# A change to a kernel

A Trainium2 kernel in raw Bass. Each change is traced through the code before it is run; then its result is given, and at the end why.

## The inputs

From the reference program:

~~~python
D_MODEL = 1024
BATCH = 1
SEQ = 1024
DEPTH = 1
N_FOX_HEADS = 8
FOX_HEAD_DIM = 64
FOX_WIDTH = N_FOX_HEADS * FOX_HEAD_DIM
N_DIFF_HEADS = 4
DIFF_QK_DIM = 64
DIFF_V_DIM = 2 * DIFF_QK_DIM
DIFF_QK_WIDTH = N_DIFF_HEADS * 2 * DIFF_QK_DIM
DIFF_WIDTH = N_DIFF_HEADS * DIFF_V_DIM
MIX_WIDTH = FOX_WIDTH + DIFF_WIDTH
IN_SIZES = (FOX_WIDTH, FOX_WIDTH, FOX_WIDTH, N_FOX_HEADS,
            DIFF_QK_WIDTH, DIFF_QK_WIDTH, DIFF_WIDTH)
IN_WIDTH = sum(IN_SIZES)
IN_SPLITS = tuple(int(v) for v in np.cumsum(IN_SIZES)[:-1])
ROPE_THETA = 500000.0
ROPE_DIM = DIFF_QK_DIM // 4
D_FF = 2816
FFN_RESIDUAL_WEIGHT = 0.5
Q_BLOCK = 128
RMS_EPS = 1e-6
DEPTH_2 = 2
CHUNK = 64
N_META = 16
EPS = 1e-6
N_EVEN = (DEPTH_2 + 1) // 2
N_ODD = DEPTH_2 // 2
CONV_W = 4
LRU_WIDTH = D_MODEL
LRU_BLOCKS = 4
LRU_BLOCK = LRU_WIDTH // LRU_BLOCKS
RG_LRU_C = 8.0
SSD_WIDTH = D_MODEL
SSD_HEAD_DIM = 64
SSD_HEADS = SSD_WIDTH // SSD_HEAD_DIM
SSD_GROUPS = 2
SSD_HPG = SSD_HEADS // SSD_GROUPS
def setup_inputs(seed=0):
    out = dict(first_inputs(seed))
    for name, value in second_inputs(seed + 1).items():
        if name != "x":
            out[name + "_2"] = value
    return out
def setup_inputs(seed=0):
    import zlib
    import numpy as np
    out = dict(_drawn_inputs(seed))
    spreads = {}
    factors = {'ffn1_post_g': 3.858,
     'mix_post_g': 3.456,
     'fox_forget_b': 8.0,
     'diff_lambda_q1': 8.0,
     'diff_subln_g': 4.391,
     'ffn2_pre_g': 5.502,
     'ffn2_post_g': 7.944,
     'lru_b_a_2': 8.0,
     'lru_b_x_2': 5.633,
     'ssd_d_2': 4.597,
     'ssd_norm_2': 2.852,
     'odd_norm_2': 3.24}
    for name, (base, spread) in spreads.items():
        noise = np.random.default_rng([zlib.crc32(name.encode()), seed]).standard_normal(out[name].shape)
        drawn = base * np.exp(spread * noise) if base else spread * noise
        out[name] = __import__('jax').numpy.asarray(drawn.astype(out[name].dtype))
    for name, factor in factors.items():
        out[name] = (out[name] * factor).astype(out[name].dtype)
    return out
~~~

## The kernel

This version passes the check below. Parts that the changes do not touch are left out, as marked.

~~~python
import itertools
import math
import concourse.bass as bass
from concourse import mybir
import numpy as np
D = 1024
T1 = 1024
META = 16
T2 = T1 + META
TK = 9 * 128
EPS = 1e-6
NEG = -1e30
# ... lines 13 to 19 left out
PASS = ("", "'", "''")
# ... lines 21 to 48 left out
UNIT_AT = {name: n for n, name in enumerate(UNITS)}
# ... lines 50 to 68 left out
    def up(self, key, by=1):
        self.n += by
        assert key not in self.vals
        self.vals[key] = self.n
        return self.h, by
# ... lines 74 to 78 left out
        self.freed, self.squares, self.steps = {}, {}, {}
# ... lines 80 to 84 left out
    def up(self, name, key, by=1):
        return self[name].up(key, by)
# ... lines 87 to 100 left out
        self.x, self.S, self.K = x, S, K
        self.seen, self.banks, self.held = {}, {}, {}
        self.nlate = self.nw = 0
    def wait_ge(self, name, key):
        sig = self.S[name]
        v = sig.val(key)
        if self.seen.get(name, 0) < v:
            self.seen[name] = v
            self.x.wait_ge(sig.h, v)
    def bank(self, b):
        for name, key in self.banks.get(b, ()):
            self.wait_ge(name, key)
class Buffers:
    def __init__(self, nc, ctx):
        self.nc = nc
        base = 16512
        at = self.at
# ... lines 118 to 139 left out
        f0 = o
        self.fxh, self.fxl = at("fxh", [8, T1], F32R, x0), at("fxl", [8, T1], F32R, x0 + 32768)
        self.rs1 = at("rs1", [512], F32, x0 + 65536)
        self.lam, self.lams = at("mlam", [256], F32, x0 + 65536), at("lams", [8], F32, f0 + 74752)
        self.acc = at("acc", [8, T1], F32, f0)
        self.fwh = [at(f"fwh{i}", [512], F32R, w0 + 4096 * i) for i in range(6)]
        self.fwl = [at(f"fwl{i}", [512], F32R, w0 + 4096 * i + 2048) for i in range(6)]
        f1 = f0 + 1024
# ... lines 148 to 155 left out
        self.fyh, self.fyl = at("fyh", [8, T1], F32, x0), at("fyl", [8, T1], F32, x0 + 32768)
# ... lines 157 to 185 left out
        self.lxin = [at("lxin0", [T2 + 8], F32, f0 + 33280), at("lxin1", [T2 + 8], F32, f0 + 70720)]
        self.lu = [at(f"lu{i}", [T2], F32, f0 + 37472 + 4160 * i) for i in range(2)]
        self.lb = [at(f"lb{i}", [T2], F32, f0 + 45792 + 4160 * i) for i in range(4)]
        self.lsm = at("lsm", [64], F32, f0 + 62432)
        self.lz = [at(f"lz{i}", [352], F32, f0 + 62688 + 1408 * i) for i in range(2)]
        self.lg = at("lg", [T2], F32, f0 + 66560)
        self.ldec, self.ltmp = at("ldec", [16], F32, f0 + 74784), at("ltmp", [64], F32, f0 + 74496)
# ... lines 193 to 199 stand in the diff
        self.sbc = at("sbc", [4, T2], F32, f0 + 36864)
        self.sbt = at("sbt", [9, 256], F32, f0 + 53504)
        self.sdt = at("sdt", [9, 16], F32, f0 + 62720)
        self.sxin = [at("sxin0", [T2 + 8], F32, f0 + 63296), at("sxin1", [T2 + 8], F32, r0)]
        self.scv = [at("scv0", [T2], F32, f0 + 67488), at("scv1", [T2], F32, r0 + 4192)]
        self.sz = [at(f"sz{i}", [352], F32, r0 + 8352 + 1408 * i) for i in range(2)]
# ... lines 206 to 270 left out
    def at(self, name, shape, dt, off):
        return self.nc.alloc_sbuf_tensor_at(name, [128] + shape, dt, offset=off)
# ... lines 273 to 275 left out
    def m(self, name):
        if name in MATS2:
            i = MATS2.index(name)
            return self.mat2[:, i * 128:(i + 1) * 128]
        i = MATS.index(name)
        return self.mat[:, i * 128:(i + 1) * 128]
    def bank(self, b, n=512, p0=0, p1=128):
        return self.ps[p0:p1, b * 512:b * 512 + n]
# ... lines 284 to 292 left out
    S, K = sp.S, sp.K
# ... lines 294 to 304 left out
def act_units(act, i):
    S, K = act.S, act.K
    while act.nw <= min(i, NUNITS - 1):
        n = act.nw
        act.wait_ge(f"ld_w{n % 2}", n)
        if n >= 3:
            act.wait_ge(*S.unit_free(n - 3))
        for name, key in ring_gates(S, n):
            act.wait_ge(name, key)
        act.x.activation(K.whi[n % 3][:, :], K.raw[n % 2][:, :], ACT.Copy).then_inc(*S.up("w_hi", n))
        act.nw += 1
def pool_units(pool, i):
    S, K = pool.S, pool.K
    while pool.nw <= min(i, NUNITS - 1):
        n = pool.nw
        pool.wait_ge("w_hi", n)
        pool.x.tensor_tensor(K.wlo[n % 3][:, :], K.raw[n % 2][:, :], K.whi[n % 3][:, :],
                             ALU.subtract).then_inc(*S.up("w_lo", n))
        pool.nw += 1
# ... lines 324 to 332 left out
def pe_product(pe, out, K, part, key, wait=None):
    S = pe.S
    for k in range(K):
        wh, wl, xh, xl = part(k)
        if wait is not None:
            wait(k)
        pe.x.matmul(out, wh, xh, start=k == 0, stop=False)
        pe.x.matmul(out, wl, xh, start=False, stop=False)
        last = pe.x.matmul(out, wh, xl, start=False, stop=k == K - 1)
        if k == K - 1:
            last.then_inc(*S.up("pe_group", key))
def eight(K, wh, wl, c0, c1):
    def part(k):
        o = k * 128
        return wh[:, o:o + 128], wl[:, o:o + 128], K.xh[:, k, c0:c1], K.xl[:, k, c0:c1]
    return part
def dve_rsqrt(dve, K, tag, st, p, n, dim, factor):
    S = dve.S
    R, V = K.t[2 + 2 * p][:, 0:n], K.t[5][:, 0:n]
# ... lines 352 to 355 left out
    dve.x.tensor_scalar(V, K.bank(2 + p, n), 1.0 / dim, EPS, ALU.mult, ALU.add).then_inc(*S.up("dve_var", (tag, st)))
    dve.wait_ge("act_rs", (tag, st))
    dve.x.tensor_tensor(V, R, V, ALU.mult).then_inc(*S.up("dve_rs", (tag, st, 0)))
    dve.wait_ge("dve_rs", (tag, st, 0))
    dve.x.scalar_tensor_tensor(V, V, -0.5 * factor, R, ALU.mult, ALU.mult).then_inc(*S.up("dve_rs", (tag, st, 1)))
    dve.wait_ge("dve_rs", (tag, st, 1))
    dve.x.scalar_tensor_tensor(R, V, 1.5 * factor, R, ALU.add, ALU.mult).then_inc(*S.up("dve_rs", (tag, st)))
class Late:
    def __init__(self, tag, c, pre, banks, dest, post=None, factor=1.0, ready=None, gates=(), xfree=(), back=None,
                 destfree=(), second=False, pairs=False):
        self.tag, self.c, self.pre, self.banks, self.dest = (tag, c), c, pre, banks, dest
        self.post, self.factor, self.ready, self.gates, self.xfree = post, factor, ready, gates, xfree
        self.back, self.destfree = back, destfree
        self.second, self.pairs = second, pairs
        self.head = not second
        if second:
            c0, c1 = self.cols = CHUNKS[c]
            self.acols = max(c0 - META, 0), c1 - META
        else:
            c0, c1 = self.acols = self.cols = HALVES[c]
# ... lines 376 to 382 left out
def mix_norms():
    return [Late("n2", c, "mix_pre_g", ((4, 5), (7, 3))[c], mixer_tiles, "ffn1_post_g", 0.5,
                 lambda k, c=c: acc_ready(1, k, c), [("pe_step", (1, STEP_AT["gate", 21, "M7"]))],
                 [("pe_step", (1, NSTEP - 1 if c else last_step("M7")))],
                 destfree=[("ft_lo", (1, NSTEP - 1))], pairs=True) for c in range(2)]
def out_norms():
    return [Late("n3", c, "ffn2_pre_g", (2 + c, (2, 4)[c]), side_tiles, "mix_post_g", 1.0,
                 lambda k, c=c: ("dve_out", (k, c)), [("pe_mix", ("mix", 95)), ("dve_mix", ("root", 7, 1))],
                 [("pe_group", ("out", 7, c))], "mix") for c in range(2)]
# ... lines 392 to 403 stand in the diff
    return V[:, 0:c1 - c0], R[:, 0:c1 - c0]
def rows_of(K, L, k):
    c0, c1 = L.cols
    return K.res[:, k, c0:c1] if L.second else K.res[:, k, META + c0:META + c1]
def high_of(K, L, k):
    c0, c1 = L.cols
    return (K.xh if L.second else K.fxh)[:, k, c0:c1]
def low_of(K, L, k):
    c0, c1 = L.cols
    return (K.xl if L.second else K.fxl)[:, k, c0:c1]
# ... lines 414 to 420 stand in the diff
    if L.post is None:
        e.wait_ge(f"ld_x{L.c}{k // 2}", 0)
    else:
        e.wait_ge("late_y", (L.tag, k))
def act_square(act, L, st, k):
    S, K = act.S, act.K
    q = act.nlate
    act.nlate += 1
    if st:
        rows_ready(act, L, k)
        src = rows_of(K, L, k)
    else:
        act.wait_ge(*L.ready(k))
        src = K.acc[:, k, L.acols[0]:L.acols[1]]
    n = L.cols[1] - L.cols[0] if st else L.acols[1] - L.acols[0]
# ... lines 436 to 444 stand in the diff
    q = pe.nlate
    pe.nlate += 1
    S.squares[L.tag, st, k] = q
    first = q
    if in_pair(L, st, k):
        if k % 2 == 0:
            return
        first = S.square_at((L.tag, st, k - 1))
        pe.wait_ge("late_add", q)
    b = L.banks[st]
    n = L.cols[1] - L.cols[0] if st else L.acols[1] - L.acols[0]
    pe.wait_ge("late_sq", q)
    begin = k == (1 if in_pair(L, st, k) else 0)
    if begin:
        pe.bank(b)
    pe.x.matmul(K.bank(b, n), K.m("ones"), square_tile(K, L, first)[:, 0:n], start=begin, stop=k == 7,
                skip_group_check=True).then_inc(*S.up("pe_late", q))
    S["pe_late"].vals[first] = S["pe_late"].n
    if k == 7:
        S["pe_late"].vals[(L.tag, st)] = S["pe_late"].n
        pe.banks[b] = [("late_root", (L.tag, st, "v"))]
def pool_pair(pool, L, k):
    S, K = pool.S, pool.K
    q, first = S.square_at((L.tag, 0, k)), S.square_at((L.tag, 0, k - 1))
    x = square_tile(K, L, first)[:, :]
    pool.wait_ge("late_sq", first)
    pool.wait_ge("late_sq", q)
    pool.x.tensor_tensor(x, x, square_tile(K, L, q)[:, :], ALU.add).then_inc(*S.up("late_add", q))
def dve_variance(dve, L, st):
    S, K = dve.S, dve.K
    V, R = norm_tiles(K, L, st)
# ... lines 476 to 483 stand in the diff
    if st and L.post is not None:
        act.wait_ge("late_y", (L.tag, 7))
    act.wait_ge("late_root", (L.tag, st, "v"))
    act.x.activation(R, V, ACT.Ln).then_inc(*S.up("late_rs", (L.tag, st, "ln")))
    act.wait_ge("late_rs", (L.tag, st, "ln"))
    act.x.activation(R, R, ACT.Exp, scale=-0.5).then_inc(*S.up("late_rs", (L.tag, st)))
def dve_root(dve, L, st):
    S, K = dve.S, dve.K
    V, R = norm_tiles(K, L, st)
    factor = 1.0 if st else L.factor
    dve.wait_ge("late_rs", (L.tag, st))
    dve.x.tensor_tensor(V, R, V, ALU.mult).then_inc(*S.up("late_root", (L.tag, st, 0)))
    dve.wait_ge("late_root", (L.tag, st, 0))
    dve.x.scalar_tensor_tensor(V, V, -0.5 * factor, R, ALU.mult, ALU.mult).then_inc(*S.up("late_root", (L.tag, st, 1)))
    dve.wait_ge("late_root", (L.tag, st, 1))
    if st == 0:
        dve.x.scalar_tensor_tensor(R, V, 1.5 * factor, R, ALU.add, ALU.mult).then_inc(*S.up("late_root", (L.tag, 0, "r")))
        return
    for g in L.destfree:
        dve.wait_ge(*g)
    pieces = L.dest(K, L.c)
    for i, (tile, o, n) in enumerate(pieces):
        key = (L.tag, 1, "r") if i == len(pieces) - 1 else (L.tag, 1, "r", i)
        dve.x.scalar_tensor_tensor(tile[:, 0:n], V[:, o:o + n], 1.5, R[:, o:o + n], ALU.add,
                                   ALU.mult).then_inc(*S.up("late_root", key))
def dve_apply(dve, L, k):
    S, K = dve.S, dve.K
    c0, c1 = L.acols
    f, y = K.acc[:, k, c0:c1], K.res[:, k, META + c0:META + c1]
    dve.wait_ge("late_root", (L.tag, 0, "r"))
    dve.x.scalar_tensor_tensor(f, f, K.v(L.post, k), norm_tiles(K, L, 0)[1], ALU.mult,
                               ALU.mult).then_inc(*S.up("late_a", (L.tag, k)))
    if L.back:
        dve.wait_ge(f"back{k}", L.back)
    dve.wait_ge("late_a", (L.tag, k))
    dve.x.tensor_tensor(y, y, f, ALU.add).then_inc(*S.up("late_y", (L.tag, k)))
def act_high(act, L, k):
    S, K = act.S, act.K
    rows_ready(act, L, k)
    for g in L.xfree:
        act.wait_ge(*g)
    act.x.activation(high_of(K, L, k), rows_of(K, L, k), ACT.Copy,
                     scale=K.v(L.pre, k)).then_inc(*S.up("late_hi", (L.tag, k)))
def dve_low(dve, L, k):
    S, K = dve.S, dve.K
    dve.wait_ge("late_hi", (L.tag, k))
    dve.x.scalar_tensor_tensor(low_of(K, L, k), rows_of(K, L, k), K.v(L.pre, k), high_of(K, L, k), ALU.mult,
                               ALU.subtract).then_inc(*S.up("late_lo", (L.tag, k)))
# ... lines 532 to 538 stand in the diff
    for L in norms:
        e.wait_ge("late_lo", (L.tag, 7))
        e.wait_ge("late_hi", (L.tag, 7))
        e.wait_ge("late_root", (L.tag, 1, "r"))
        e.wait_ge("pe_late", (L.tag, 1))
STD = 2
ORDER = ("M1", "M5", "M6", "M3", "M7", "M2", "M4")
KT = 11
# ... lines 547 to 561 left out
STEPS = _ffn_steps()
STEP_AT = {s: n for n, s in enumerate(STEPS)}
NSTEP = len(STEPS)
FIRST_GATE = 4 * STD
FIRST_DOWN = FIRST_GATE + 7 * (22 - STD)
def _down_loads(table):
    at, count = {}, 0
    for n in range(FIRST_DOWN, NSTEP):
        at[n] = list(range(count, count + len(table[STEPS[n][1]])))
# ... lines 571 to 575 left out
def last_step(m):
    return STEP_AT["down", m, KT - 1]
def ring(K, n):
# ... lines 579 to 583 left out
def row_slot(K, i):
    return K.frow[i % 8]
def down_raw(K, n):
    _, m, k = STEPS[n]
    return K.fsum[k] if m in ("M5", "M6") else raw_slot(K, RAW_AT[n][0])
def down_row(K, n):
# ... lines 590 to 596 stand in the diff
    e.wait_ge(f"ld_fr{i // 4 % 2}{i % 4}", (f, "down", i))
def row_landed(e, f, i):
    e.wait_ge(f"ld_fh{i % 8}", (f, i))
def same(step, m):
    return STEP_AT[step[:2] + (m,)]
def raw_sum(e, f, n):
    S, K, step = e.S, e.K, STEPS[n]
# ... lines 604 to 609 left out
    if m == "M6":
        e.wait_ge("fw_lo", (f, same(step, "M5")))
    elif m == "M3":
        e.wait_ge("fw_lo", (f, same(step, "M1")))
        e.wait_ge("dve_fsum", (f, same(step, "M6")))
    elif m == "M7":
        e.wait_ge("fw_lo", (f, same(step, "M6")))
# ... lines 617 to 619 left out
def dve_down_sum(dve, f, n):
    if not FIRST_DOWN <= n < NSTEP or STEPS[n][1] not in RAW_SUMS:
        return
    S, K = dve.S, dve.K
    _, m, k = STEPS[n]
    total, at = K.fsum[k], RAW_AT[n]
# ... lines 626 to 628 left out
    if m == "M5":
        dve.wait_ge("pe_step", (f, STEP_AT["gate", 21, "M4"]))
        out, x, y, op = total, first, raw_slot(K, at[1]), ALU.add
    elif m == "M6":
        dve.wait_ge("fw_lo", (f, STEP_AT["down", "M5", k]))
        out, x, y, op = total, total, first, ALU.subtract
    else:
        dve.wait_ge("dve_fsum", (f, STEP_AT["down", "M6", k]))
        out, x, y, op = first, first, total, ALU.subtract
    dve.x.tensor_tensor(out, x, y, op).then_inc(*S.up("dve_fsum", (f, n)))
def act_operand(act, f, n):
    if n >= NSTEP:
        return
    S, K, step = act.S, act.K, STEPS[n]
# ... lines 643 to 645 left out
        last = UNIT_AT["OUT.7'"]
# ... lines 647 to 655 left out
    act.x.activation(ring(K, n)[0], raw, ACT.Copy).then_inc(*S.up("fw_hi", (f, n)))
def pool_operand(pool, f, n):
    if n >= NSTEP:
        return
    S, K, step = pool.S, pool.K, STEPS[n]
# ... lines 661 to 663 left out
    pool.x.tensor_tensor(lo, raw, hi, ALU.subtract).then_inc(*S.up("fw_lo", (f, n)))
def act_row(act, f, n):
    if not FIRST_DOWN <= n < NSTEP:
        return
    S, K = act.S, act.K
    act.wait_ge(*S.step_free(f, n - 4 if n >= FIRST_DOWN + 4 else STEP_AT["gate", 21, "M1"]))
    row_landed(act, f, ROW_AT[n][0])
    act.x.activation(row_ring(K, n)[0], down_row(K, n), ACT.Copy).then_inc(*S.up("ft_hi", (f, n)))
def dve_row_low(dve, f, n):
    if not FIRST_DOWN <= n < NSTEP:
        return
# ... lines 675 to 680 stand in the diff
        hi, lo, _ = mixed(K, m, i)
        return hi, lo
    k, (c0, c1) = {"M1": (i, HALVES[1]), "M3": (4 + i, HALVES[0]), "M2": (4 + i, HALVES[1])}[m]
    return K.fxh[:, k, c0:c1], K.fxl[:, k, c0:c1]
def mixed(K, m, i):
    if m == "M4":
# ... lines 687 to 697 left out
def pe_ffn(pe, f, norms, after):
    S, K = pe.S, pe.K
    def operand(n):
        pe.wait_ge("fw_lo", (f, n))
        return ring(K, n)
    def std(j):
        at = 4 * j
        def part(first, c0, c1):
            def of(k):
                wh, wl = operand(at + first + k // 4)
# ... lines 708 to 710 left out
        for c, (c0, c1) in enumerate(HALVES):
# ... lines 712 to 727 left out
    def gate(n):
        _, j, m = STEPS[n]
        b = pair_bank(j % 2, m)
        wh, wl = operand(n)
# ... lines 732 to 740 left out
        last.then_inc(*S.up("pe_step", (f, n)))
        S.steps[f, n] = "pe_step", (f, n)
        sem, what = GATE_READ[m]
        pe.banks[b] = [(sem, (f, j, what))]
    def down(n):
        _, m, k = STEPS[n]
        end = k == KT - 1
        wh, wl = operand(n)
        pe.wait_ge("ft_lo", (f, n))
# ... lines 750 to 763 left out
        S.steps[f, n] = "pe_step", (f, n)
# ... lines 765 to 774 left out
def act_mix(act, f, m, part, pre):
    S, K = act.S, act.K
    def scaled(out, src, i, key):
        act.x.activation(out, src, ACT.Copy, scale=K.v(pre, i)).then_inc(*S.up("act_mix", key))
    for i in range(4):
# ... lines 780 to 785 left out
        else:
            act.wait_ge("dve_mixsum", (f, m, i))
            act.x.activation(hi, t, ACT.Copy, scale=1.0 if m == "M4" else -1.0).then_inc(*S.up("act_mix", (f, m, i)))
def act_ffn(act, f, norms, after):
    S, K = act.S, act.K
# ... lines 791 to 794 left out
    def copied(j, m, what, tile, free):
        for name, key in free:
            act.wait_ge(name, key)
        act.wait_ge("pe_step", (f, STEP_AT["gate", j, m]))
        act.x.activation(tile, K.bank(pair_bank(j % 2, m)), ACT.Copy).then_inc(*S.up("act_fe", (f, j, what)))
# ... lines 800 to 840 left out
    for n in range(FIRST_GATE + 3, NSTEP):
        act_operand(act, f, n + 4)
        before = STEPS[n - 1]
        if before[0] == "gate" and n > FIRST_GATE + 3:
            beside(before[1], before[2])
# ... lines 846 to 851 stand in the diff
def dve_scaled(dve, f, j, c, norms):
    S, K = dve.S, dve.K
    tile = (K.rs0, K.rs1)[c][:, :]
    b = 2 * ((2 * j + c) % 2)
    u = 4 * (j % 2) + 2 * c
    dve.wait_ge("late_root", (norms[c].tag, 1, "r"))
# ... lines 858 to 861 left out
def dve_mix(dve, f, m, part, pre):
    S, K = dve.S, dve.K
    for i in range(4):
# ... lines 865 to 886 left out
        else:
            if m == "M6":
                dve.wait_ge("dve_mixsum", (f, "M7", i))
                dve.wait_ge("dve_mixsum", (f, "M4", i))
            ins = dve.x.scalar_tensor_tensor(lo, t, -1.0, hi, ALU.mult, ALU.subtract)
        ins.then_inc(*S.up("dve_mixlo", (f, m, i)))
def dve_ffn(dve, f, norms, after):
    S, K = dve.S, dve.K
# ... lines 895 to 906 left out
    def read(j, m, out, other, op, what):
        dve.wait_ge("pe_step", (f, STEP_AT["gate", j, m]))
# ... lines 909 to 912 left out
    def difference(j, out, x, y, *need):
        for what in need:
            dve.wait_ge("dve_fe", (f, j) + (what if isinstance(what, tuple) else (what,)))
        dve.x.tensor_tensor(out, x, y, ALU.subtract).then_inc(*S.up("dve_fe", (f, j, "D")))
# ... lines 917 to 960 left out
    def total(m, p):
        k, c = OUT_OF[m][0] + p, OUT_OF[m][1]
        acc, bank = K.acc[:, k, 512 * c:512 * c + 512], K.bank(down_bank(m, p))
# ... lines 964 to 989 left out
    for n in range(FIRST_GATE, NSTEP):
        before = STEPS[n - 1]
# ... lines 992 to 1010 left out
def acc_ready(f, k, c):
    return "dve_acc", (f, (("M3", "M2"), ("M7", "M4"))[k // 4][c], k % 4)
def pool_mix(pool, f):
    S, K = pool.S, pool.K
# ... lines 1015 to 1020 left out
    for L in norms:
# ... lines 1022 to 1035 left out
    S, K = e.S, e.K
    c0, c1 = HALVES[c]
    e.x.dma_start(K.res[:, k:k + 2, META + c0:META + c1], A["x"][:, k:k + 2, c0:c1]).then_inc(*S.up(f"ld_x{c}{k // 2}", 0, 16))
def sp_ffn(sp, A, f):
    S, K = sp.S, sp.K
# ... lines 1041 to 1067 left out
    def store(j):
# ... lines 1069 to 1076 left out
        first, second, third = (1, 3, 0) if j < STD else (1, 0, 3)
# ... lines 1078 to 1147 left out
def act_in(act, norms):
    S, K = act.S, act.K
# ... lines 1150 to 1160 left out
    act.wait_ge("dve_lru", "e1")
# ... lines 1162 to 1176 left out
def dve_constants(dve):
    S, K = dve.S, dve.K
    dve.wait_ge("ld_mat", 0)
    dve.wait_ge("ld_masks", 0)
    for n, (out, src) in enumerate(((K.idb, K.m("ident")), (K.cmb, K.t[0][:, 0:128]), (K.smb, K.t[0][:, 128:256]))):
        dve.x.tensor_copy(out[:, :], src).then_inc(*S.up("dve_const", n))
# ... lines 1183 to 1192 left out
def dve_in(dve, norms):
    decay = Decay(dve)
    dve.wait_ge("ld_vec", 0)
    for L in norms:
# ... lines 1197 to 1213 left out
class IntoMixerPE:
    def __init__(self, pe, norms):
        self.pe, self.norms = pe, norms
    def begin(self):
        pass
    def beside(self, ft):
        for k in {2: range(4), 4: range(4, 8)}.get(ft, ()):
            pe_square(self.pe, self.norms[0], 0, k)
    def end(self):
        for k in range(8):
            pe_square(self.pe, self.norms[1], 0, k)
class IntoMixerAct:
    def __init__(self, act, norms):
# ... lines 1227 to 1232 stand in the diff
            act_square(act, a, 0, k)
        if ft == 6:
            act_root(act, a, 0)
        if ft >= 7:
            act_high(act, a, ft - 7)
    def end(self):
# ... lines 1239 to 1256 left out
class IntoMixerDve:
    def __init__(self, dve, norms):
        self.dve, self.norms = dve, norms
# ... lines 1260 to 1270 left out
    def end(self):
# ... lines 1272 to 1292 left out
class IntoMixerPool:
    def __init__(self, pool, norms):
        self.pool, self.norms = pool, norms
# ... lines 1296 to 1300 left out
    def end(self):
        pool_units(self.pool, UNIT_AT["IN.24"])
        for k in (1, 3, 5):
            pool_pair(self.pool, self.norms[1], k)
        pool_units(self.pool, UNIT_AT["IN.24"] + 2)
class IntoEvenPE:
    def __init__(self, pe, norms):
        self.pe, self.norms = pe, norms
# ... lines 1309 to 1355 stand in the diff
        self.dve, self.norms = dve, norms
# ... lines 1357 to 1404 stand in the diff
        dve_root(dve, d, 1)
class IntoEvenPool:
    def __init__(self, pool, norms):
        self.pool, self.norms = pool, norms
# ... lines 1409 to 1415 stand in the diff
        pool.wait_ge("fw_lo", (2, NSTEP - 1))
        for ti in range(2):
            pool.x.memset(K.lxin[ti][:, 0:3], 0.0).then_inc(*pool.S.up("pool_lru", ("zero", ti)))
OUT_SUMS = [[(0, 0, k) for k in range(4)],
            [(0, 0, k) for k in range(4, 8)] + [(1, 0, 0)],
# ... lines 1421 to 1428 left out
    for c, st, k in OUT_SUMS[f]:
# ... lines 1430 to 1433 left out
    for c, st, k in OUT_SUMS[f]:
# ... lines 1435 to 1495 left out
def _mixer_places():
    out, prev, waiting = [], None, None
    ring = itertools.count()
# ... lines 1499 to 1625 left out
def pe_mixer(pe, norms, after):
    S, K = pe.S, pe.K
    PS = K.ps
    def gate(c):
        c0, c1 = HALVES[c]
        i, wh, wl = pe_unit(pe, "IN.24")
# ... lines 1632 to 1634 left out
        pe.banks[c] = [("dve_mix", ("z8", c))]
        S.freed[i] = "pe_group", ("gate", c)
    def project(t):
        for w, (which, u) in enumerate(MIX_PROJ):
            i, wh, wl = pe_unit(pe, mixer_unit(t, u))
# ... lines 1640 to 1655 left out
    def rows():
        c0, c1 = HALVES[0]
        for f in range(8):
            i, wh, wl = pe_unit(pe, f"OUT.{f}")
# ... lines 1660 to 1673 left out
    def top(t, qb, h, r, beside=None):
# ... lines 1675 to 1696 left out
        if h == qb // 4:
            for i in range(2):
                e = (b + i) * 512 + s1 - s0
                last = pe.x.matmul(PS[:, e - 128:e], K.idb[:, :], K.cmb[:, :], start=False, stop=False,
                                   skip_group_check=True)
            last.then_inc(*S.up("pe_mix", ("max", t, qb, h)))
        pe.banks[b] = pe.banks[b + 1] = [("dve_mix", ("max", t, qb, h))]
# ... lines 1704 to 1730 left out
        pe.banks[b] = pe.banks[b + 1] = [("act_mix", ("p", n))]
# ... lines 1732 to 1735 left out
        pe.banks[5] = [("dve_mix", ("spread", t, c))]
# ... lines 1737 to 1761 left out
            last = pe.x.matmul(PS[64 * i:64 * i + 64, 2560:3072], K.m("ones")[:, 0:64], sum_tile(K, t, c)[:, i, :])
        last.then_inc(*S.up("pe_mix", ("total", t, c)))
        pe.banks[5] = [("dve_mix", ("rec", t, c))]
# ... lines 1765 to 1772 left out
        pe.banks[b] = [("act_prj", ("flip", t, c))]
# ... lines 1774 to 1779 left out
        c0, c1 = HALVES[c]
# ... lines 1781 to 1802 left out
        last = pe.x.matmul(PS[:, 8 * b:8 * b + 8], K.mnc[0:8, 128 * b:128 * b + 128], K.mat[0:8, 0:8])
    last.then_inc(*S.up("pe_mix", "ct"))
    pe.banks[0] = [("dve_mix", "ct")]
    scores = None
    for at, (what, arg, r) in enumerate(MIXER):
# ... lines 1808 to 1834 left out
    c0, c1 = HALVES[1]
    for f in range(8):
        i, wh, wl = pe_unit(pe, f"OUT.{f}'")
# ... lines 1838 to 1841 left out
        pe.banks[b] = [("dve_out", (f, 1))]
        S.freed[i] = "pe_group", ("out", f, 1)
        pe_out_step(pe, after, f)
    pe_out_end(pe, after)
def act_mixer(act, norms, after):
    S, K = act.S, act.K
# ... lines 1848 to 1897 left out
        c0, c1 = HALVES[c]
# ... lines 1899 to 1910 left out
        c0, c1 = HALVES[c]
        act.wait_ge("dve_mix", ("sum", t, c))
        act.x.activation(K.mb[:, 0, :], K.ot[:, t, c0:c1], ACT.Square).then_inc(*S.up("act_mix", ("square", t, c)))
    def var(t, c, r):
        R, V = K.mb[:, 0, :], K.mb[:, 1, :]
# ... lines 1916 to 1920 left out
        (c0, c1), (k0, k1) = HALVES[c], PARTS[p]
# ... lines 1922 to 1968 left out
def dve_mixer(dve, norms, after):
    S, K = dve.S, dve.K
# ... lines 1971 to 1977 left out
    dve.x.tensor_scalar(K.mones[:, :], K.m("ones"), -1.0, None, ALU.mult).then_inc(*S.up("dve_mix", "ones"))
    for c, (c0, c1) in enumerate(HALVES):
# ... lines 1980 to 2009 left out
        c0, c1 = HALVES[0]
# ... lines 2011 to 2041 left out
        c0, c1 = HALVES[c]
# ... lines 2043 to 2053 left out
        c0, c1 = HALVES[c]
# ... lines 2055 to 2064 left out
        c0, c1 = HALVES[c]
# ... lines 2066 to 2078 left out
    def root(t, c):
        c0, c1 = HALVES[c]
        o = K.ot[:, t, c0:c1]
        R, V = K.mb[:, 0, :], K.mb[:, 1, :]
# ... lines 2083 to 2132 left out
    c0, c1 = HALVES[1]
# ... lines 2134 to 2139 left out
    S, K = pool.S, pool.K
    pool.wait_ge("ld_meta", 0)
    for c, (c0, c1) in enumerate(((0, META + 512), (META + 512, T2))):
# ... lines 2143 to 2183 left out
        c0, c1 = HALVES[c]
# ... lines 2185 to 2193 left out
        (c0, c1), (k0, k1) = HALVES[c], PARTS[p]
# ... lines 2195 to 2230 left out
def even_places(e, first, conv_in, conv, out_rows, gate, recur, z_unit, finish=lambda g, tj: None):
# ... lines 2232 to 2256 left out
FIRST_BANK = {"E.0": (0, 1, 2), "E.1": (3, 4, 3), "E.8": (6, 5, 7)}
# ... lines 2258 to 2265 left out
def pe_unit3(pe, name, banks, freed):
    S, K = pe.S, pe.K
    i, wh, wl = pe_unit(pe, name)
    for c, (c0, c1) in enumerate(CHUNKS):
# ... lines 2270 to 2272 left out
        pe.banks[b] = [freed(c)]
    S.freed[i] = "pe_group", (name, 2)
def gate_free(g, tj):
    if tj:
        return [("dve_conv", (2 * g, 3))]
    return [("dve_lru", ("gate", g - 1, 0))] if g else []
def pe_even(pe, norms):
    S, K = pe.S, pe.K
# ... lines 2281 to 2299 stand in the diff
        tile = 2 * g + ti
        pe_unit3(pe, f"E.{tile}", conv_banks(ti), lambda c: ("dve_lru", ("xin", tile, c)))
    def gate(g, tj):
        pe_unit3(pe, f"E.{8 + 2 * g + tj}", gate_banks(g, tj), lambda c: ("dve_lru", ("silu", g, tj, c)))
    def recur(g, tj):
# ... lines 2305 to 2320 left out
    def out_rows(g, hh):
        i, wh, wl = pe_unit(pe, f"EO.{g}.{hh}")
# ... lines 2323 to 2333 left out
        S.freed[i] = "pe_group", ("EO", g, 4 * hh + 3, 2)
# ... lines 2335 to 2337 left out
def act_even(act, norms):
    S, K = act.S, act.K
# ... lines 2340 to 2342 left out
    def sigmoid(g, tj, c):
        c0, c1 = CHUNKS[c]
        act.wait_ge("dve_lru", ("gs", g, tj, c))
# ... lines 2346 to 2360 left out
    def conv(g, ti):
# ... lines 2362 to 2365 left out
        act.x.activation(K.uh[:, ti, :], K.lu[ti][:, :], ACT.Copy).then_inc(*S.up("act_lru", ("uh", g, ti)))
# ... lines 2367 to 2370 left out
    def recur(g, tj):
        tile = 2 * g + tj
        act_units(act, UNIT_AT[f"L.{g}"] + 1)
        for which, dst, bname in ((0, R_, "lru_b_a_2"), (1, I_, "lru_b_x_2")):
            if (g, tj) != (0, 0):
                pg, pt = (g, 0) if tj else (g - 1, 1)
                act.wait_ge("dve_lru", ("ir" if which == 0 else "scan", pg, pt))
# ... lines 2378 to 2409 left out
        for c, (c0, c1) in enumerate(CHUNKS):
# ... lines 2411 to 2417 left out
def dve_conv_rows(dve, tile, c):
    S, K = dve.S, dve.K
    c0, c1 = CHUNKS[c]
    x, out = K.lxin[tile], K.lu[tile][:, c0:c1]
    def key(k):
        return (tile, k) if c == 2 else (tile, k, c)
    dve.wait_ge("dve_lru", ("xin", tile, c))
    dve.x.tensor_scalar(out, x[:, c0:c1], K.v("lru_conv_w_2", tile), K.v("lru_conv_b_2", tile), ALU.mult,
                        ALU.add).then_inc(*S.up("dve_conv", key(0)))
    for k in range(1, 4):
        dve.wait_ge("dve_conv", key(k - 1))
        dve.x.scalar_tensor_tensor(out, x[:, c0 + k:c1 + k], K.v("lru_conv_w_2", 8 * k + tile), out, ALU.mult,
                                   ALU.add).then_inc(*S.up("dve_conv", key(k)))
def dve_conv4(dve, out, x, wname, nw, bname, tile, key, steps=range(4)):
    S, K = dve.S, dve.K
# ... lines 2433 to 2440 left out
class Decay:
    def __init__(self, dve):
        self.dve, self.S, self.n = dve, dve.S, 0
        K = dve.K
        self.L, self.E1, self.Z, self.Z2 = [K.ltmp[:, 8 * i:8 * i + 8] for i in range(4)]
# ... lines 2446 to 2452 left out
        dve, step, S, L, E1 = self.dve, self.step, self.S, self.L, self.E1
        step(dve.x.tensor_scalar(L, self.lam, -1.0, None, ALU.mult))
        dve.x.tensor_tensor(E1, L, self.lam, ALU.min).then_inc(*S.up("dve_lru", "e1"))
# ... lines 2456 to 2463 left out
    def end(self):
        dve, step, S, L, Z, Z2, AC = self.dve, self.step, self.S, self.L, self.Z, self.Z2, self.AC
# ... lines 2466 to 2471 left out
        dve.x.tensor_scalar(self.N8, AC, -1.0, None, ALU.mult).then_inc(*S.up("dve_lru", "n8"))
def dve_xin(dve, g, ti, c, b):
    S, K = dve.S, dve.K
    tile = 2 * g + ti
    c0, c1 = CHUNKS[c]
    dve.wait_ge("pe_group", (f"E.{tile}", c))
    if g:
        dve.wait_ge("dve_conv", (tile - 2, 3))
        if ti == 0:
            dve.wait_ge("dve_lru", ("gate", g - 1, 1))
    dve.x.tensor_tensor(K.lxin[ti][:, 3 + c0:3 + c1], K.bank(b, c1 - c0), K.lr[c][:, 0:c1 - c0],
                        ALU.mult).then_inc(*S.up("dve_lru", ("xin", tile, c)))
def dve_gate(dve, g, tj, c):
    S, K = dve.S, dve.K
    c0, c1 = CHUNKS[c]
    for free in gate_free(g, tj):
        dve.wait_ge(*free)
    dve.wait_ge("pe_group", (f"E.{8 + 2 * g + tj}", c))
    dve.x.tensor_tensor(gate_tile(K, tj)[:, c0:c1], K.bank(gate_banks(g, tj)[c], c1 - c0), K.lr[c][:, 0:c1 - c0],
                        ALU.mult).then_inc(*S.up("dve_lru", ("gs", g, tj, c)))
def dve_first_root(dve, c):
    dve.wait_ge("late_root", (("n4", c), 1, "r"))
    dve.wait_ge("fw_lo", (2, NSTEP - 1))
    dve.wait_ge("pool_lru", ("zero", 1))
def dve_first(dve, c):
    dve_first_root(dve, c)
    for ti in range(2):
        dve_xin(dve, 0, ti, c, FIRST_BANK[f"E.{ti}"][c])
    dve_gate(dve, 0, 0, c)
def dve_even(dve, norms):
    S, K = dve.S, dve.K
# ... lines 2503 to 2506 left out
        c0, c1 = CHUNKS[c]
# ... lines 2508 to 2525 left out
    def conv(g, ti, steps=range(4)):
# ... lines 2527 to 2529 left out
                dve.wait_ge("dve_lru", ("xin", tile, c))
# ... lines 2531 to 2548 left out
        dve.x.tensor_scalar(L_, L_, 1e-18, None, ALU.max).then_inc(*S.up("dve_lru", ("clip", g, tj)))
# ... lines 2550 to 2645 left out
def pe_flip(pe, k, parts=range(3)):
    S, K = pe.S, pe.K
    PS = K.ps
    src = K.scv[k % 2] if k < 8 else None
# ... lines 2650 to 2966 left out
def act_scan(act):
# ... lines 2968 to 2999 left out
    def turn(c):
# ... lines 3001 to 3003 left out
        for half in range(2):
            b = 6 + half
            src = r3(PS[:, b * 512:b * 512 + 512], 4)[:, :, 0:n]
# ... lines 3007 to 3136 left out
def _eb_order():
    head = [(f, c) for c in range(3) for f in range(3)]
# ... lines 3139 to 3160 left out
def pe_even_out(pe):
# ... lines 3162 to 3171 left out
    def paced(c):
        def wait(k):
# ... lines 3174 to 3177 left out
    for f, c in EB_ORDER:
        c0, c1, w = columns(c)
        i, wh, wl = pe_unit(pe, f"EB.{f}")
        part = eight(K, wh, wl, c0, c1)
        wait = paced(c) if f == 0 else None
# ... lines 3183 to 3194 left out
def pe_odd_sum(pe, c, k):
# ... lines 3196 to 3200 left out
    pe.x.matmul(K.bank(b, columns(c)[2]), K.m("ones"), odd_square(K, c, k), start=k == 0, stop=k == 7,
                skip_group_check=True).then_inc(*S.up("pe_odd_sum", (c, k)))
# ... lines 3203 to 3489 left out
def pe_odd(pe):
    S, K = pe.S, pe.K
    PS = K.ps
    for c, (c0, c1) in enumerate(CHUNKS):
        for k in range(3):
            i, wh, wl = pe_unit(pe, f"Q.{24 + k}")
# ... lines 3496 to 3506 left out
    def project(t):
        for which, w in ODD_PROJ:
            i, wh, wl = pe_unit(pe, f"Q.{8 * w + t}")
# ... lines 3510 to 3534 left out
    def rows():
        c0, c1 = CHUNKS[0]
        for f in range(8):
            i, wh, wl = pe_unit(pe, f"QO.{f}")
# ... lines 3539 to 3586 left out
    def sums(it):
# ... lines 3588 to 3637 left out
def act_odd(act):
# ... lines 3639 to 3701 left out
    def sums(it):
# ... lines 3703 to 3730 left out
def dve_odd(dve):
# ... lines 3732 to 3787 left out
    def sums(it):
# ... lines 3789 to 3926 left out
def pe_final(pe):
    S, K = pe.S, pe.K
    for what, arg in LAST:
        if what == "row":
# ... lines 3931 to 3933 left out
            i, wh, wl = pe_unit(pe, f"QO.{f}{PASS[c]}")
# ... lines 3935 to 3939 left out
        elif what == "square":
# ... lines 3941 to 3947 left out
            pe.x.matmul(K.bank(b, c1 - c0), K.m("ones"), last_square(K, ci, k, c1 - c0), start=k == 0, stop=k == 7,
                        skip_group_check=True).then_inc(*S.up("pe_stat", (("last", ci), 0) if k == 7 else q))
# ... lines 3950 to 3952 left out
def act_final(act):
    S, K = act.S, act.K
    odd_end(act)
    for what, arg in LAST:
# ... lines 3957 to 3969 left out
        elif what == "root":
            c0, c1 = CUTS[arg]
            R = K.t[2 + 2 * (arg % 2)][:, 0:c1 - c0]
# ... lines 3973 to 3977 left out
def dve_final(dve):
    S, K = dve.S, dve.K
    odd_end(dve)
    for what, arg in LAST:
# ... lines 3982 to 3988 left out
        elif what == "apply":
# ... lines 3990 to 3992 left out
            R = K.t[2 + 2 * (ci % 2)][:, 0:c1 - c0]
# ... lines 3994 to 4213 left out
~~~

## The check

Each version is built for the chip and then run in the instruction-level simulator with its race detector on. The run must end, and the outputs must be finite and agree with the reference within bounds. A version can fail by a data race, a semaphore race, a deadlock, NaN or inf, wrong values, a read of memory that it has not written, or a refusal by the build. The simulator fills memory that was never written with NaN and refuses most reads of bytes that still belong to an earlier tile. The race detector takes semaphore waits and drains, with what follows from them, as order. Queue order serves between TensorE's matmuls and transposes, except in the row-tile case below; on another engine it does not order a compute instruction's write after an earlier compute instruction's read, whatever the distance. It also counts as data races, when nothing orders them, two engines on one PSUM bank and 32-partition quadrant, reads included; two matmuls from different row tiles of one tiling mode into one bank and quadrant; and two Pool instructions in which different Q7 cores both read or both write the same 16 partitions, the cores being counted from each operand's start partition. A wait on an engine's compute instruction covers its earlier compute instructions. Most reads of SBUF or PSUM bytes last written under another tensor's name are refused, padding included.

## Change 1, to the kernel above

~~~diff
--- before.py
+++ after.py
@@ -193,7 +193,11 @@
         self.lzs = [at(f"lzs{i}", [352], F32, f0 + 1408 * i) for i in range(6)]
         self.lr = [self.rs0] + self.lz
         self.sr = [self.rs0, at("sr1", [352], F32, f0 + 71648), at("sr2", [352], F32, f0 + 73056)]
-        self.lq = [at(f"lq{i}", [352], F32, f0 + o) for i, o in enumerate((45792, 47200, 60800))]
+        self.frl = at("frl", [512], F32R, f1 + 36864)
+        self.la = [self.fyh[:, 4 + i, 512:864] for i in range(4)] + [self.fyl[:, 4 + i, 640:992] for i in range(4)]
+        self.la.append(self.fyl[:, 3, 640:992])
+        self.lq = [at(f"lq{i}", [352], F32, f0 + o)
+                   for i, o in enumerate([39936 + 1408 * i for i in range(7)] + [55648, 60800])]
         self.lv = [self.t[5], at("lv1", [352], F32, f0 + 50016), at("lv2", [352], F32, f0 + 51424)]
         self.ly = [self.t[4], at("ly1", [352], F32, f0 + 52832), at("ly2", [352], F32, f0 + 54240)]
         self.sx = at("sx", [9, 1024], F32, f0)
@@ -392,12 +396,68 @@
 def even_tiles(K, c):
     return [(K.lr[c], 0, CHUNKS[c][1] - CHUNKS[c][0])]
 def even_norms():
-    return [Late("n4", c, "even_norm_2", ((0, 1, 2)[c], (5, 7, 0)[c]), even_tiles, "ffn2_post_g", 0.5,
-                 lambda k, c=c: acc_ready(2, k, min(c, 1)), [("fw_lo", (2, NSTEP - 1)), ("ft_lo", (2, NSTEP - 1))],
-                 [("pe_step", (2, NSTEP - 1))], destfree=[("ft_lo", (2, NSTEP - 1))], second=True) for c in range(3)]
+    end = ("pe_step", (2, NSTEP - 1))
+    return [Late("n4", c, "even_norm_2", ((4, 7, 2)[c], (5, 7, 0)[c]), even_tiles, "ffn2_post_g", 0.5,
+                 lambda k, c=c: acc_ready(2, k, min(c, 1)),
+                 xfree=([("pe_step", (2, last_step("M7")))], [end, ("pe_late", (("n4", 2), 0, 0))], [end])[c],
+                 destfree=[("ft_lo", (2, NSTEP - 1))], second=True) for c in range(3)]
+def _square_places():
+    g = range(9, 18)
+    order = [((0, 0, k), k) for k in range(8)]
+    order += [((0, 1, k), (*g[0:7], 8)[k]) for k in range(8)]
+    order += [((1, 0, k), k) for k in range(4)] + [((2, 0, k), 4 + k) for k in range(4)]
+    order += [((1, 0, 4 + k), g[k]) for k in range(4)] + [((2, 0, 4 + k), g[4 + k]) for k in range(4)]
+    order += [((c, 1, k), g[4 + (4 + 8 * (c - 1) + k) % 5]) for c in (1, 2) for k in range(8)]
+    out, used = {}, {}
+    for (c, st, k), tile in order:
+        out[c, st, k] = tile, used.get(tile)
+        used[tile] = (("n4", c), st, k // 4)
+    return out
+SQUARE_AT = _square_places()
+def act_quarter(act, L, st, k):
+    S, K = act.S, act.K
+    tile, before = SQUARE_AT[L.c, st, k]
+    if st:
+        rows_ready(act, L, k)
+        src = rows_of(K, L, k)
+    else:
+        act.wait_ge(*L.ready(k))
+        src = K.acc[:, k, L.acols[0]:L.acols[1]]
+    if before is not None:
+        act.wait_ge("pe_late", before)
+    act.x.activation(quarter_tile(K, L, st, k), src, ACT.Square).then_inc(*S.up("late_sq", (L.tag, st, k)))
+def quarter_tile(K, L, st, k):
+    n = norm_tiles(K, L, st)[0].shape[1]
+    tile = SQUARE_AT[L.c, st, k][0]
+    return (K.la + K.lq)[tile][:, 0:n]
+def pe_quarters(pe, L, st, half):
+    S, K = pe.S, pe.K
+    b = L.banks[st]
+    n = norm_tiles(K, L, st)[0].shape[1]
+    if half == 0:
+        pe.bank(b)
+    for j in range(4):
+        pe.wait_ge("late_sq", (L.tag, st, 4 * half + j))
+    for j in range(4):
+        last = pe.x.matmul(K.bank(b, n, 32 * j, 32 * j + 32), K.m("ones")[:, 0:32], quarter_tile(K, L, st, 4 * half + j),
+                           start=half == 0, stop=half == 1, skip_group_check=True)
+    last.then_inc(*S.up("pe_late", (L.tag, st, half)))
+    if half:
+        pe.banks[b] = [("late_rs", (L.tag, st, "sums"))]
+def act_quarters(act, L, st):
+    S, K = act.S, act.K
+    V = norm_tiles(K, L, st)[0]
+    act.wait_ge("pe_late", (L.tag, st, 1))
+    act.x.activation(V, K.bank(L.banks[st], V.shape[1]), ACT.Copy).then_inc(*S.up("late_rs", (L.tag, st, "sums")))
+def pe_joined(pe, L, st):
+    S, K = pe.S, pe.K
+    V, b = norm_tiles(K, L, st)[0], L.banks[st]
+    pe.wait_ge("late_rs", (L.tag, st, "sums"))
+    pe.x.matmul(K.bank(b, V.shape[1]), K.m("ones"), V).then_inc(*S.up("pe_late", (L.tag, st)))
+    pe.banks[b] = [("late_root", (L.tag, st, "v"))]
 def norm_tiles(K, L, st):
     c0, c1 = L.cols if st else L.acols
-    if L.head:
+    if L.head or (L.c, st) == (0, 0):
         V, R = K.nt[2 * L.c], K.nt[2 * L.c + 1]
     else:
         V, R = (K.lv[L.c], K.ly[L.c]) if L.second else (K.t[5 + 2 * L.c], K.t[4 + 2 * L.c])
@@ -414,7 +474,7 @@
 def square_tile(K, L, q):
     if L.head:
         return K.sq[q % 4]
-    return K.lq[q % 3] if L.second else K.t[8 + q % 4]
+    return K.t[8 + q % 4]
 def in_pair(L, st, k):
     return L.pairs and st == 0 and k < 6
 def rows_ready(e, L, k):
@@ -436,9 +496,8 @@
     if k == 0:
         for g in L.gates:
             act.wait_ge(*g)
-    ring = 3 if L.second else 4
-    if q >= ring:
-        act.wait_ge("pe_late", q - ring)
+    if q >= 4:
+        act.wait_ge("pe_late", q - 4)
     act.x.activation(square_tile(K, L, q)[:, 0:n], src, ACT.Square).then_inc(*S.up("late_sq", q))
 def pe_square(pe, L, st, k):
     S, K = pe.S, pe.K
@@ -476,8 +535,8 @@
     dve.wait_ge("pe_late", (L.tag, st))
     if st and L.post is not None:
         dve.wait_ge("late_root", (L.tag, 0, "r"))
-    dve.x.tensor_scalar(V, K.bank(L.banks[st], V.shape[1]), 1.0 / D, EPS, ALU.mult,
-                        ALU.add).then_inc(*S.up("late_root", (L.tag, st, "v")))
+    dve.x.tensor_scalar(V, K.bank(L.banks[st], V.shape[1]), 1.0 / (32 * D if L.second else D), EPS,
+                        ALU.mult, ALU.add).then_inc(*S.up("late_root", (L.tag, st, "v")))
 def act_root(act, L, st):
     S, K = act.S, act.K
     V, R = norm_tiles(K, L, st)
@@ -532,7 +591,10 @@
 def pe_paced(pe, L, st):
     def wait(k):
         pe.wait_ge("late_lo", (L.tag, k))
-        if st and k:
+        if st and L.second:
+            if k == 4:
+                pe_quarters(pe, L, 1, 0)
+        elif st and k:
             pe_square(pe, L, 1, k - 1)
     return wait
 def late_done(e, norms):
@@ -590,7 +652,7 @@
     return row_slot(K, ROW_AT[n][0])
 def row_ring(K, n):
     s = (n - FIRST_DOWN) % 4
-    return K.fxh[:, s, 512:1024], K.fxl[:, s, 512:1024]
+    return K.fxh[:, s, 512:1024], K.frl[:, :] if s == 3 else K.fxl[:, s, 512:1024]
 def raw_landed(e, f, step, q):
     e.wait_ge(f"ld_fr{step[1] % 2}{q}", (f, "gate", step[1], 0))
 def slot_landed(e, f, i):
@@ -675,6 +737,8 @@
     S, K = dve.S, dve.K
     hi, lo = row_ring(K, n)
     dve.wait_ge("ft_hi", (f, n))
+    if n == FIRST_DOWN + 3:
+        dve.wait_ge("pe_step", (f, STEP_AT["gate", 21, "M7"]))
     dve.x.tensor_tensor(lo, down_row(K, n), hi, ALU.subtract).then_inc(*S.up("ft_lo", (f, n)))
 def gate_rows(K, m, i):
     if m in ("M5", "M6", "M7", "M4"):
@@ -846,6 +910,8 @@
         act_row(act, f, n + 3)
         if n == FIRST_DOWN:
             after.begin()
+        if STEPS[n][1] == "M2":
+            after.ahead(STEPS[n][2])
         if STEPS[n][1] == "M4":
             after.beside(STEPS[n][2])
     after.end()
@@ -1227,6 +1293,8 @@
         self.act, self.norms = act, norms
     def begin(self):
         exp_ln(self.act)
+    def ahead(self, ft):
+        pass
     def beside(self, ft):
         act, (a, b) = self.act, self.norms
         for k in {0: range(4), 3: range(4, 8)}.get(ft, ()):
@@ -1309,47 +1377,77 @@
     def begin(self):
         pass
     def beside(self, ft):
-        pass
+        pe, a = self.pe, self.norms[0]
+        if ft == 0:
+            pe_quarters(pe, a, 0, 0)
+            pe_quarters(pe, a, 0, 1)
+        elif ft == 1:
+            pe_joined(pe, a, 0)
+        elif ft == 8:
+            pe_quarters(pe, a, 1, 0)
+        elif ft == 9:
+            pe_quarters(pe, a, 1, 1)
     def end(self):
-        for L in self.norms[0:2]:
-            for k in range(8):
-                pe_square(self.pe, L, 0, k)
+        pe, (a, b, d) = self.pe, self.norms
+        pe_joined(pe, a, 1)
+        pe_quarters(pe, b, 0, 0)
+        pe_quarters(pe, d, 0, 0)
 class IntoEvenAct:
     def __init__(self, act, norms):
         self.act, self.norms = act, norms
     def begin(self):
         exp_ln(self.act)
+    def ahead(self, ft):
+        act, a = self.act, self.norms[0]
+        if ft == 1:
+            act.wait_ge("pe_step", (2, STEP_AT["gate", 21, "M4"]))
+        for k in {1: (0, 1), 2: (2, 3), 4: (4, 5), 5: (6, 7)}.get(ft, ()):
+            act_quarter(act, a, 0, k)
     def beside(self, ft):
-        pass
+        act, (a, b, d) = self.act, self.norms
+        if ft == 1:
+            act_quarters(act, a, 0)
+        elif ft == 2:
+            act_root(act, a, 0)
+        elif 4 <= ft < 8:
+            for k in (2 * ft - 8, 2 * ft - 7):
+                act_high(act, a, k)
+                act_quarter(act, a, 1, k)
+        elif ft == 8:
+            for L in (b, d):
+                for k in range(4):
+                    act_quarter(act, L, 0, k)
+            act_units(act, UNIT_AT["E.0"])
+        elif ft == 9:
+            act_units(act, UNIT_AT["E.1"])
     def end(self):
         act, (a, b, d) = self.act, self.norms
-        for k in range(8):
-            act_square(act, a, 0, k)
-        act_units(act, UNIT_AT["E.0"])
-        act_root(act, a, 0)
-        for k in range(8):
-            act_square(act, b, 0, k)
-        act_units(act, UNIT_AT["E.1"])
-        for k in range(8):
-            act_high(act, a, k)
-            act_square(act, a, 1, k)
-            if k == 3:
-                act_root(act, b, 0)
+        act.wait_ge("fw_lo", (2, NSTEP - 1))
+        act.wait_ge("ft_lo", (2, NSTEP - 1))
+        act_quarters(act, a, 1)
+        for k in range(4, 8):
+            act_quarter(act, b, 0, k)
         act_units(act, UNIT_AT["E.8"])
-        for k in range(8):
-            act_square(act, d, 0, k)
+        act_quarters(act, b, 0)
+        act_root(act, a, 1)
+        act_root(act, b, 0)
+        for k in range(4, 8):
+            act_quarter(act, d, 0, k)
         for k in range(8):
             act_high(act, b, k)
-            act_square(act, b, 1, k)
+            act_quarter(act, b, 1, k)
             if k == 3:
-                act_root(act, a, 1)
+                act_quarters(act, d, 0)
             if k == 5:
                 act_root(act, d, 0)
         for k in range(8):
             act_high(act, d, k)
-            act_square(act, d, 1, k)
+            act_quarter(act, d, 1, k)
             if k == 3:
+                act_quarters(act, b, 1)
+            if k == 5:
                 act_root(act, b, 1)
+        act_quarters(act, d, 1)
         act_root(act, d, 1)
 class IntoEvenDve:
     def __init__(self, dve, norms):
@@ -1357,48 +1455,51 @@
     def begin(self):
         pass
     def beside(self, ft):
-        pass
+        dve, a = self.dve, self.norms[0]
+        if ft == 2:
+            dve_variance(dve, a, 0)
+        elif ft == 3:
+            dve_root(dve, a, 0)
+        elif 4 <= ft < 8:
+            for k in (2 * ft - 8, 2 * ft - 7):
+                dve_apply(dve, a, k)
+                if k:
+                    dve_low(dve, a, k - 1)
+        elif ft == 8:
+            dve_low(dve, a, 7)
     def end(self):
         dve, (a, b, d) = self.dve, self.norms
-        dve_variance(dve, a, 0)
-        dve_root(dve, a, 0)
-        for k in range(8):
-            dve_apply(dve, a, k)
-            if k:
-                dve_low(dve, a, k - 1)
-            if k == 3:
-                dve_variance(dve, b, 0)
-            if k == 5:
-                dve_root(dve, b, 0)
-        dve_low(dve, a, 7)
+        dve_variance(dve, a, 1)
+        dve_variance(dve, b, 0)
+        dve_root(dve, a, 1)
+        dve_root(dve, b, 0)
         for k in range(8):
             dve_apply(dve, b, k)
             if k:
                 dve_low(dve, b, k - 1)
-            if k == 2:
-                dve_variance(dve, a, 1)
-            if k == 4:
-                dve_root(dve, a, 1)
             if k == 5:
                 dve_variance(dve, d, 0)
             if k == 7:
                 dve_root(dve, d, 0)
         dve_low(dve, b, 7)
-        K = dve.K
-        dve.wait_ge("dve_lru", "n8")
-        dve.x.tensor_copy(K.lsm[:, 32:48], K.ldec[:, :]).then_inc(*dve.S.up("dve_lru", "decay"))
-        dve_first(dve, 0)
         for k in range(8):
             dve_apply(dve, d, k)
             if k:
                 dve_low(dve, d, k - 1)
             if k == 2:
+                dve_first_root(dve, 0)
+                dve_xin(dve, 0, 0, 0, FIRST_BANK["E.0"][0])
+            if k == 5:
                 dve_variance(dve, b, 1)
-            if k in (1, 3):
-                dve_conv_rows(dve, k // 2, 0)
-            if k == 4:
-                dve_root(dve, b, 1)
         dve_low(dve, d, 7)
+        K = dve.K
+        dve.wait_ge("dve_lru", "n8")
+        dve.x.tensor_copy(K.lsm[:, 32:48], K.ldec[:, :]).then_inc(*dve.S.up("dve_lru", "decay"))
+        dve_xin(dve, 0, 1, 0, FIRST_BANK["E.1"][0])
+        dve_gate(dve, 0, 0, 0)
+        dve_root(dve, b, 1)
+        for ti in range(2):
+            dve_conv_rows(dve, ti, 0)
         dve_first(dve, 1)
         dve_conv_rows(dve, 0, 1)
         dve_variance(dve, d, 1)
@@ -1409,7 +1510,8 @@
     def begin(self):
         pass
     def beside(self, ft):
-        pass
+        if ft in (8, 9):
+            pool_units(self.pool, UNIT_AT["E.0"] + ft - 8)
     def end(self):
         pool, K = self.pool, self.pool.K
         pool_units(pool, UNIT_AT["E.8"])
@@ -2281,19 +2383,29 @@
     def first():
         freed = {"E.0": lambda c: ("dve_lru", ("xin", 0, c)), "E.1": lambda c: ("dve_lru", ("xin", 1, c)),
                  "E.8": lambda c: ("dve_lru", ("silu", 0, 0, c))}
+        a, b, d = norms
+        def head(k):
+            pe.wait_ge("late_lo", (a.tag, 7))
+            if k == 3:
+                pe_quarters(pe, b, 0, 1)
+            if k == 5:
+                pe_joined(pe, b, 0)
         for c, (c0, c1) in enumerate(CHUNKS):
             for name in FIRST:
                 i, wh, wl = pe_unit(pe, name)
-                b = FIRST_BANK[name][c]
-                pe.bank(b)
-                pe_product(pe, K.bank(b, c1 - c0), 8, eight(K, wh, wl, c0, c1), (name, c),
-                           pe_paced(pe, norms[c], name == "E.0"))
-                pe.banks[b] = [freed[name](c)]
-                if name == "E.0":
-                    pe_square(pe, norms[c], 1, 7)
-                    if c == 0:
-                        for k in range(8):
-                            pe_square(pe, norms[2], 0, k)
+                bank = FIRST_BANK[name][c]
+                pe.bank(bank)
+                wait = None if name != "E.0" else pe_paced(pe, norms[c], 1) if c else head
+                pe_product(pe, K.bank(bank, c1 - c0), 8, eight(K, wh, wl, c0, c1), (name, c), wait)
+                pe.banks[bank] = [freed[name](c)]
+                if c and name == "E.0":
+                    pe_quarters(pe, norms[c], 1, 1)
+                if c and name == "E.1":
+                    pe_joined(pe, norms[c], 1)
+                if (c, name) == (0, "E.1"):
+                    pe_quarters(pe, d, 0, 1)
+                if (c, name) == (0, "E.8"):
+                    pe_joined(pe, d, 0)
                 if c == 2:
                     S.freed[i] = "pe_group", (name, 2)
     def conv_in(g, ti):
~~~

### Trace

1. Hunks in order.
- Buffers: new `frl` at `f1+36864`; `la` = nine 352-column views of `fyh`/`fyl`; `lq` goes from 3 to 9 tiles.
- `even_norms`: stage-0 banks (0,1,2) become (4,7,2); `gates` dropped; `xfree` is per chunk.
- New `SQUARE_AT`, `act_quarter`, `pe_quarters`, `act_quarters`, `pe_joined`; `norm_tiles` sends (0,0) to `nt`.
- `square_tile` and `act_square` lose the ring of 3; the variance divides by `32 * D`.
- `pe_paced` issues quarters at k=4; `row_ring` slot 3 low becomes `frl`, with a DVE wait on gate 21 M7.
- `ahead` hook in the ACT loop; `IntoEven*` bodies move chunk 0 into the down steps.
- `pe_even.first` is reordered.

2. Arithmetic. `pe_quarters` multiplies `ones[:, 0:32]` by tile 4·half+j into partitions 32j..32j+31. Quadrant j holds the sums of tiles j and 4+j, on 32 equal rows. `pe_joined` sums 128 rows, giving 32 times the total. `1.0 / (32 * D)` cancels it. Both stages of all three chunks use this path, so the constant is consistent.

3. PSUM flags. Are the four `start=True` matmuls into one bank safe? The Trainium skill says `first_mm` clears the bank only on the quadrants written, so j=1 leaves quadrant 0 alone, and half 1 accumulates in each. All contract 128 rows, so there is one row tile, and TensorE order serves. Starts 0/32/64/96 are legal column tiles. Widths of at most 352 fp32 fit one bank.

4. `la` against live x bytes. `fxh` ring rows s=0..3 hold 2048–4096, 6144–8192, 10240–12288, 14336–16384. `la[0..3]` hold 18432–19840, 22528–23936, 26624–28032, 30720–32128. Those are rows 4..7, second half, which gate M2 read. `ahead(1)` waits `("gate", 21, "M4")`, the last gate matrix in `ORDER`, before the first write.

5. Early `act_high(a, k)` writes `xh[k, 0:352]`. With rows of 4160 bytes: k=1 4160–5568, k=3 12480–13888, k=4 16640–18048, k=7 29120–30528. None meets a ring row or `la[0..3]`. The placement of `xl` is left out; if it follows `xh`, then relative to `fxl` k=2 ends at 10240, exactly where ring row 2 begins, and k=3 spans 12992–14400, which would hit old slot 3 at 14336. That slot is now `frl`. `la[8]` starts at 14848 and `la[4]` at 18944, after k=4's end at 18560. The layout fits.

6. Chunk 1's `xh[4, 352:704]` is 18048–19456 and overlaps `la[0]`. Its `xfree` holds the last down step and `("pe_late", (("n4", 2), 0, 0))`. PE issues b's half 0 before d's, so tiles 0..7 have been read.

7. `frl` is at f0+37888..39936. Tenants of that region in the gates and in the mixer hand-off are in left-out lines. The printed wait, gate 21 M7, names the release, and later ring turns are held by ACT's `step_free(n-4)` through `ft_hi`.

8. `lq` against `lu`. `lu[0]` is f0+37472–41632 and `lu[1]` ends at 45792; `lq[0..3]` cover 39936–45568. DVE's first convolution writes `lu[0]` 37472–38880 (over `frl`) and `lu[1]` 41632–43040 (over `lq[1]`, `lq[2]`). The last squares there are (1,0,5) and (1,0,6), read before `pe_joined(b, 0)`, which `dve_variance(b, 0)` waited for. `frl`'s last read is covered by `late_hi` of b, behind the last step. `lq[4]` starts at 45568, met only by chunk 2 of `lu[1]`; chunk 2's printed DVE work follows the wait for `pe_late(d, 1)`.

9. Reuse keys. (1,1,0) takes g[8] with no previous user; (1,1,1) takes g[4] after (2,0) half 1; (1,1,5) takes g[8] after (1,1) half 0; (2,1,5) takes g[6] after (2,1) half 0. Each previous key is one that `pe_quarters` publishes.

10. Can (0,1,k) at M4 ft 4..7 hit rows still live? It uses g[0..6], 39936–49792, and `la[8]`, avoiding 55648 and 60800. Row and sum buffers lie in unseen lines, so this stays unproved. The old gate `fw_lo`/`ft_lo` reappears at the start of ACT `end`, before g[7], g[8] and the `lv` tiles are written.

11. Deadlock, down steps. PE ft0 needs squares from ACT's M2 ft 1..5. ACT ft1 needs PE ft0; PE ft1 needs the ACT copy; DVE ft2, ACT ft2 and DVE ft3 follow. ACT ft4 needs `late_y` from DVE ft4, and DVE's `low(0)` needs `high(0)`, which comes first. At ft8 ACT has already issued operand n+4 and row n+3 to the end, so blocking on E.0 starves nothing it feeds. Bank 4 at PE ft0 waits for a reader in unseen lines; the mixer's norm already takes bank 4 in this phase, but at ft 2, so ft 0 is tighter.

12. Deadlock, end. `head(5)` needs ACT's copy of b, which precedes `act_root(a, 1)`. `act_quarter(b, 1, 1)` needs `pe_quarters(d, 0, 1)` after E.1 chunk 0, fed by ACT's earlier d squares. `act_quarter(b, 1, 5)` needs quarters issued at k=4 with `late_lo(b, 4)`, whose `high` is issued already. `act_quarter(d, 1, 5)` needs `pe.bank(0)`, freed by `dve_xin(0,0,0)` at d's k=2, and `joined(b, 1)`, fed by ACT at k=3. DVE's variance of b at k=5 follows `low(4)`. E.1 chunk 2 on bank 3 needs the later `dve_xin(0,1,0)`, which waits only on older work. No cycle appears.

13. Banks. b's stage 1 reuses 7 after `late_root(b, 0, v)`; E.1 chunk 1 on 4 and E.8 chunk 1 on 5 wait for a's variances; E.0 chunk 2 on 2 waits for d's; E.8 chunk 2 on 7 waits for b's stage 1. `pe_joined` overwrites only after ACT's copy.

14. V and R reuse. `act_quarters(b, 1)` writes `lv1`, which `dve_root(b, 0)` read; ACT has waited `late_y(b, 7)` for its squares. `act_quarters(d, 1)` likewise. Chunk 0 uses `nt` for stage 0 and `t[5]` for stage 1, so they do not meet.

15. Moved decay copy. `ldec` at 74784 lies in `lxin1` columns 1016–1032, written in chunk 2 only. `dve_conv_rows(1, 0)` waits `xin` 1, later than `decay` on the same semaphore, which orders that later write after the read.

16. Weighing. Every printed chain closes. The riskiest new accesses are `frl` and the stage-1 squares at f0+39936 during the last down steps, resting on the gate 21 M7 and M4 waits. Byte fits such as 10240 and 14848 hold where they can be computed. The forecast is a pass, the residual risk being a race in the hidden layout or a stall on bank 4.

Verdict before the run: it passes the check (chance of passing: 75 in 100).

### Result

The version passed the check. It also gave the right result on a Trainium2 chip.

## Why change 1 passed

A near version deadlocked:

~~~text
DeadlockException: Deadlock detected!
simulate(): machine quiescent with 18 timeline(s) still parked — deadlock:
  core 0 I-10913: parked on SemWait { wait: SyncWait { sync_type: semaphore, id: 127, ant_name: Some("dve_lru"), wait_mode: sem_ge_imm, wait_value: Some(27), wait_reg: None }, receive_overhead_ns: 12 }
  core 0 I-25431: parked on SemWait { wait: SyncWait { sync_type: semaphore, id: 105, ant_name: Some("pe_late"), wait_mode: sem_ge_imm, wait_value: Some(90), wait_reg: None }, receive_overhead_ns: 8 }
[cut]
~~~

From that version to this one:

~~~diff
--- before.py
+++ after.py
@@ -1487,4 +1487,7 @@
             if k:
                 dve_low(dve, d, k - 1)
+            if k == 2:
+                dve_first_root(dve, 0)
+                dve_xin(dve, 0, 0, 0, FIRST_BANK["E.0"][0])
             if k == 5:
                 dve_variance(dve, b, 1)
@@ -1493,5 +1496,6 @@
         dve.wait_ge("dve_lru", "n8")
         dve.x.tensor_copy(K.lsm[:, 32:48], K.ldec[:, :]).then_inc(*dve.S.up("dve_lru", "decay"))
-        dve_first(dve, 0)
+        dve_xin(dve, 0, 1, 0, FIRST_BANK["E.1"][0])
+        dve_gate(dve, 0, 0, 0)
         dve_root(dve, b, 1)
         for ti in range(2):
~~~

The tightest place is PSUM bank 0. `FIRST_BANK["E.0"]` puts E.0 chunk 0 there, and the third norm's stage-1 sums use it too, by `(5, 7, 0)[c]`. At k=4 of E.0 chunk 2, `pe_quarters(pe, L, 1, 0)` calls `pe.bank(0)`, which waits for `("dve_lru", ("xin", 0, 0))`. ACT's `act_quarter(act, d, 1, 5)` reuses the tile of (2,1,0), so it waits for `pe_late` of that half.

The near version ran this `dve_xin` inside `dve_first(dve, 0)`, after `dve_low(dve, d, 7)`. That needs `act_high` of tile 7, queued on ACT behind the blocked square: PE waits for DVE, DVE for ACT, ACT for PE. The passing version calls `dve_xin(dve, 0, 0, 0, FIRST_BANK["E.0"][0])` at `if k == 2:`, before any of DVE's work that depends on ACT passing square 5.

The message shows waits on `dve_lru` 27 and `pe_late` 90, likely PE's and ACT's. The second matches a count: 26 for n2, 32 for n3, an inferred 16 for the first norms, then the 16th n4 increment, this half. The value 27 cannot be recounted from printed lines. The rule, that each engine issues its queue in order while a bank waits for its reader, comes from the code and the message.

The trace in hindsight. The forecast was right. Step 12 decided it: it names `act_quarter(d, 1, 5)`, bank 0 and "`dve_xin(0,0,0)` at d's k=2", the same chain that the near version broke. One step is false: step 8 says of `lq[4]` "met only by chunk 2 of `lu[1]`". `lq[4]` spans f0+45568 to 46976, and `lb[0]` starts at f0+45792, so it meets that too. Steps 5 (placement of `xl`), 7, 10 and 11 (earlier reader of bank 4) rested on left-out lines. The pass settles their doubts for the simulator: no race on `frl` or the early squares, no stall on bank 4. The chip run gave the right result but does not prove the absence of a race.

To carry over. When a norm's sums reuse a PSUM bank that a product's result occupies, follow the bank's freeing read on its engine's queue. It must stand before any work that waits for what another engine has queued behind an instruction held by those sums, here through a reused square tile.
